# A change to a kernel

A Trainium2 kernel in raw Bass. Each change is traced through the code before it is run; then its result is given, and at the end why.

## The inputs

From the reference program:

~~~python
D_MODEL = 1024
BATCH = 1
SEQ = 256
DEPTH = 1
D_MIX = 512
N_BRANCH = 3
GLA_HEADS = 4
GLA_DK = 64
GLA_DV = 128
GLA_RANK = 16
GLA_TAU = 16.0
GLA_CHUNK = 64
POOL_WINDOWS = (2, 4, 8, 16)
POOL_GROUPS = 4
POOL_GC = D_MIX // POOL_GROUPS
MOBA_HEADS = 8
MOBA_DH = D_MIX // MOBA_HEADS
MOBA_BLOCK = 256
MOBA_TOPK = 3
MOBA_QBLOCK = 128
D_FF = -(-8 * D_MODEL // (3 * 256)) * 256
EPS = 1e-6
NEG = -1e30
IN_SIZES = (GLA_HEADS * GLA_DK, GLA_HEADS * GLA_DK, GLA_HEADS * GLA_DV, GLA_RANK,
            GLA_HEADS * GLA_DV, D_MIX, D_MIX, D_MIX, D_MIX, N_BRANCH * D_MODEL)
D_IN = sum(IN_SIZES)
CHUNK = 64
NEG_BIG = -1e30
HG_HEADS = 8
HG_DK = 128
HG_DV = 128
HG_QK = HG_HEADS * HG_DK
HG_W = HG_HEADS * HG_DV
ML_HEADS = 4
ML_DQK = 128
ML_DV = 256
ML_CONV = 4
ML_QK = ML_HEADS * ML_DQK
ML_W = ML_HEADS * ML_DV
MB_HEADS = 16
MB_P = 64
MB_GROUPS = 4
MB_N = 128
MB_CONV = 4
MB_W = MB_HEADS * MB_P
MB_CONV_DIM = MB_W + 2 * MB_GROUPS * MB_N
D_FF_2 = 2816
FFN_CONV = 3
def setup_inputs(seed=0):
    out = dict(first_inputs(seed))
    for name, value in second_inputs(seed + 1).items():
        if name != "x":
            out[name + "_2"] = value
    return out
def setup_inputs(seed=0):
    import zlib
    import numpy as np
    out = dict(_drawn_inputs(seed))
    spreads = {}
    factors = {'hg_norm_g_2': 7.161,
     'ml_conv_b_2': 8.0,
     'ml_norm_g_2': 7.109,
     'mb_conv_b_2': 6.664,
     'mb_d_2': 4.949,
     'mb_norm_g_2': 3.735,
     'ffn_conv_b_2': 6.475,
     'norm2_g_2': 5.228}
    for name, (base, spread) in spreads.items():
        noise = np.random.default_rng([zlib.crc32(name.encode()), seed]).standard_normal(out[name].shape)
        drawn = base * np.exp(spread * noise) if base else spread * noise
        out[name] = jnp.asarray(drawn.astype(out[name].dtype))
    for name, factor in factors.items():
        out[name] = (out[name] * factor).astype(out[name].dtype)
    return out
~~~

## The kernel

This version passes the check below. Parts that the changes do not touch are left out, as marked.

~~~python
import concourse.bass as bass
from concourse import mybir
from contextlib import ExitStack
import numpy as np
F32 = mybir.dt.float32
F32R = mybir.dt.float32r
I32 = mybir.dt.int32
ACT = mybir.ActivationFunctionType
ALU = mybir.AluOpType
AX = mybir.AxisListType
T = 256
D = 1024
KT = D // 128
FF = 2816
FT = FF // 128
PW = 2048
EPS = 1e-6
NEG = -1e30
RING = 3
# ... lines 20 to 28 left out
POST_GAIN = {1: 32, 3: 32, 6: 12}
# ... lines 30 to 69 left out
PAIR = dict(enumerate(PAIRS1)) | {BLK2 + n: s for n, s in enumerate(PAIRS2)}
W_GLA, W_MOBA, W_BRANCH, W_OUT = (6, 8), (14, 12), (26, 6), (32, 4)
W_START = (0, 6)
W_HGRN, W_MLSTM, W_SSD, W_BRANCH2, W_OUT2 = (
    (BLK2 + first, n) for first, n in ((0, 24), (24, 16), (40, 20), (60, 4), (64, 4)))
# ... lines 75 to 88 left out
CIDENT, CLEVEL = 0, 128
# ... lines 90 to 93 left out
def constants():
# ... lines 95 to 99 left out
    for n, half in enumerate(LEVELS[3:]):
# ... lines 101 to 106 left out
    for g, w in enumerate((2, 4, 8, 16)):
# ... lines 108 to 118 left out
def program(nc, ctx, stream, xt, cols, consts, masks, g1w, g2w, poolw, rows_w, rows, gains, out):
# ... lines 120 to 122 left out
    def S(name):
        if name not in sems:
            sems[name] = ctx.enter_context(nc.semaphore(name))
        return sems[name]
    raw = sb("raw", [128, RING, PW])
    whi = sb("whi", [128, RING, PW], F32R)
    wlo = sb("wlo", [128, RING, PW], F32R)
    X = sb("X", [128, 2, D])
# ... lines 131 to 136 left out
    P = sb("P", [128, POOL_TILES, T])
    C = sb("C", [128, NCONST])
    CR = sb("CR", [128, 276], F32R)
# ... lines 140 to 144 left out
    RF = sb("RF", [128, 384], F32R)
# ... lines 146 to 149 left out
    pp = [ctx.enter_context(nc.psum_tensor(f"pp{i}", [128, 512], F32)) for i in range(RING)]
    pm = ctx.enter_context(nc.psum_tensor("pm", [128, 5 * 512], F32))
    arrived = [S(f"weights_arrived{i}") for i in range(RING)]
    hi_ready, lo_ready, pair_done = (S(n) for n in ("hi_ready", "lo_ready", "pair_done"))
    conv_started = S("conv_started")
    ident = C[:, CIDENT:CIDENT + 128]
    def col(name, i=0):
        return PC[:, COLS[name] + i:COLS[name] + i + 1]
    CHUNKS = [(0, 0), (0, 1), (1, 0), (1, 1)]
    def scaled(h, c):
        return P[:, OUT + 4 * h + 2 * c:OUT + 4 * h + 2 * c + 2, :].rearrange("p a t -> p (a t)")
    def chunk(h, c):
        return X[:, h, c * 512:c * 512 + 512]
    block = ctx.enter_context(nc.Block())
    @block.sync
    def _(sp):
        def load(p, slot):
            src = stream[p] if isinstance(p, int) else stream[bass.ds(p, 1), :, :].rearrange("a p n -> p (a n)")
            sp.dma_start(raw[:, slot, :], src).then_inc(arrived[slot], 16)
# ... lines 169 to 176 stand in the diff
        for name, dst, src in (("G1W", G1W, g1w), ("G2W", G2W, g2w), ("PLW", PLW, poolw), ("RW", RW, rows)):
            sp.dma_start(dst[:, :], src).then_inc(S(f"loaded_{name}"), 16)
        whole = (NPAIRS - RING) // RING
        with sp.Fori(1, 1 + whole) as i:
            for slot in range(RING):
                sp.wait_ge(lo_ready, i * RING + (slot + 1 - RING))
                load(i * RING + slot, slot)
# ... lines 184 to 191 stand in the diff
        return pm[:, n * 512:(n + 1) * 512]
    def split_hi(act, p, slot, turn):
        act.wait_ge(arrived[slot], turn * 16 + 16)
        if not isinstance(p, int) or p >= RING:
            act.wait_ge(pair_done, p - (RING - 1))
        act.activation(whi[:, slot, :], raw[:, slot, :], ACT.Copy).then_inc(hi_ready, 1)
    def split_lo(dve, p, slot):
        dve.wait_ge(hi_ready, p + 1)
# ... lines 200 to 205 stand in the diff
        return done
    def first_pair(pe, slot, rewrite):
        for need, passes in (("x_hi", ((whi, XH), (wlo, XH))), ("x_lo", ((whi, XL),))):
# ... lines 209 to 214 stand in the diff
                        done = pe.matmul(pp[slot][:, half * 256:half * 256 + 256], w[:, slot, at:at + 128], x[:, k, :],
                                         start=need == "x_hi" and k == 0 and half == 0 and w is whi,
# ... lines 217 to 223 stand in the diff
        w = [t[:, slot, :] for t in (whi, wlo)]
        if form == "BR1":
            q = p - (FFN1 - 10)
            for g in range(4):
                br = (4 * q + g) % 3
                dst = (pp[slot][:, g * 256:g * 256 + 256] if g < 2
                       else bank(slot)[:, (g - 2) * 256:(g - 2) * 256 + 256])
                for k in range(4):
                    y = [Y[:, 8 * part + br * 4 + k if br < 2 else 16 + 8 * part + k, :] for part in range(2)]
                    at = (g * 4 + k) * 128
                    done = three_passes(pe, dst, [u[:, at:at + 128] for u in w], y, k == 0, k == 3)
            done.then_inc(pair_done, 1)
# ... lines 236 to 240 left out
        for half in range(2):
            for k in range(KT):
# ... lines 243 to 250 left out
                done = three_passes(pe, dst, lhs, rhs, k == 0, k == KT - 1)
        done.then_inc(pair_done, 1)
    def out_pair(pe, p, slot, n, rewrite):
        kh, c = divmod(n, 2)
        pe.wait_ge(lo_ready, p + 1)
# ... lines 256 to 259 left out
        order = [(kq, h) for kq in range(4) for h in range(2)] if kh == 0 else [(kq, h) for h in range(2) for kq in range(4)]
        for kq, h in order:
            k = 4 * kh + kq
            if h == 0 and k % 2 == 0:
                pe.wait_ge(S("x_hi"), 4 * rewrite + k // 2 + 1)
                pe.wait_ge(S("x_lo"), 4 * rewrite + k // 2 + 1)
            done = token_passes(pe, acc(h, c), slot, k, h, kq * 512, k == 0, k == KT - 1)
            if kh == 1 and kq == 3 and h == 0:
                done.then_inc(S("acc_done"), 1)
        done.then_inc(pair_done, 1)
    def token_passes(pe, dst, slot, k, h, at, first, last):
        t = slice(h * 128, h * 128 + 128)
        pe.matmul(dst, XH[:, k, t], whi[:, slot, at:at + 512], start=first, stop=False, skip_group_check=True)
        pe.matmul(dst, XH[:, k, t], wlo[:, slot, at:at + 512], start=False, stop=False, skip_group_check=True)
        return pe.matmul(dst, XL[:, k, t], whi[:, slot, at:at + 512], start=False, stop=last, skip_group_check=True)
    def evac_act(act, p, spec):
        form, kind, at, arg = spec
# ... lines 277 to 279 left out
        if kind == "copy":
            act.activation(P[:, at:at + 2, :], ps[:, :].rearrange("p (a t) -> p a t", a=2), ACT.Copy,
                           scale=arg).then_inc(S("act_taken"), 1)
        elif kind == "tanh":
            act.activation(P[:, at:at + 2, :], ps[:, :].rearrange("p (a t) -> p a t", a=2), ACT.Tanh,
                           scale=arg).then_inc(S("act_taken"), 1)
        elif kind == "copyA":
            act.activation(P[:, at:at + arg + 1:arg, :], ps[:, :].rearrange("p (a t) -> p a t", a=2),
                           ACT.Copy).then_inc(S("act_taken"), 1)
        elif kind == "conv":
            for h in range(2):
                act.activation(P[:, at + h, :], ps[:, h * 256:h * 256 + 256], ACT.Identity,
                               bias=col("conv_b", arg + h), scale=col("conv_w", 72 + arg + h)).then_inc(conv_started, 1)
    dve_count = {"conv": 0}
    def evac_dve(dve, p, spec):
        form, kind, at, arg = spec
        ps = pp[p % RING]
        own = (S("dve_taken"), taken(p)[1])
        if kind == "conv":
# ... lines 299 to 301 left out
            for k in (2, 1, 0):
                lag = 3 - k
                for h in range(2):
                    if before[h]:
                        settled(dve, before[h])
                    i = dve.scalar_tensor_tensor(P[:, at + h, lag:], ps[:, h * 256:h * 256 + 256 - lag],
                                                 col("conv_w", 24 * k + arg + h), P[:, at + h, lag:],
                                                 ALU.mult, ALU.add)
                    if (k, h) == (0, 1):
                        i.then_inc(S("dve_taken"), 1)
                    else:
                        before[h] = mark(dve, i)
            settled(dve, before[0])
            dve.wait_ge(*own)
        elif kind == "mix2":
# ... lines 317 to 320 left out
            dve.scalar_tensor_tensor(dst, P[:, g:g + 2, :], 1.0, flat, ALU.add, ALU.mult).then_inc(S("dve_taken"), 1)
            if arg:
                dve.wait_ge(*own)
                i = dve.tensor_tensor(HF[:, 2 * at:2 * at + 2, :], HF[:, 2 * at:2 * at + 2, :], P[:, g:g + 2, :], ALU.add)
# ... lines 325 to 328 left out
        elif kind == "mix1":
            dve.wait_ge(pair_done, p + 1)
            groups = [divmod(4 * at + g, 3) for g in range(4)]
            for g, (m, br) in enumerate(groups):
# ... lines 333 to 335 left out
                i = dve.scalar_tensor_tensor(P[:, gt, :] if br else HF[:, m, :], P[:, gt, :], 1.0, src, ALU.add, ALU.mult)
                if g == 3:
                    i.then_inc(S("dve_taken"), 1)
                else:
                    last = mark(dve, i)
            settled(dve, last)
            for g, (m, br) in enumerate(groups):
                if g == 3:
                    dve.wait_ge(*own)
                if br:
                    i = dve.tensor_tensor(HF[:, m, :], HF[:, m, :], P[:, GATE1 + 8 * br + m, :], ALU.add)
# ... lines 347 to 350 left out
    def wait_evac(eng, p, of=("act_taken", "dve_taken")):
# ... lines 352 to 360 left out
    def mark(eng, ins):
        name = "chain_" + chains["names"][id(eng)]
        chains[name] = chains.get(name, 0) + 1
        ins.then_inc(S(name), 1)
        return chains[name]
    def settled(eng, n):
        eng.wait_ge(S("chain_" + chains["names"][id(eng)]), n)
    def link(eng, ins):
        settled(eng, mark(eng, ins))
    class Stream:
# ... lines 371 to 373 left out
        def start(self):
            for p in range(2):
                if self.who == "act":
                    split_hi(self.eng, p, p, 0)
                elif self.who == "dve":
                    split_lo(self.eng, p, p)
        def ahead(self, p):
            if p + 2 < NPAIRS:
                if self.who == "act":
                    split_hi(self.eng, p + 2, (p + 2) % RING, (p + 2) // RING)
                elif self.who == "dve":
                    split_lo(self.eng, p + 2, (p + 2) % RING)
        def evac(self, p):
            if p in PAIR:
                if self.who == "act":
                    evac_act(self.eng, p, PAIR[p])
                elif self.who == "dve":
                    evac_dve(self.eng, p, PAIR[p])
        def go(self, n=1):
            for _ in range(n):
# ... lines 394 to 396 left out
                if self.who == "pe" and PAIR[p][0] == "T":
                    out_pair(self.eng, p, p % RING, PAIR[p][2], self.rewrite)
                elif self.who == "pe":
# ... lines 400 to 402 left out
                    pair_matmuls(self.eng, p, p % RING, PAIR[p][0], self.rewrite)
                    self.rewrite = None
                else:
                    self.ahead(p)
                    if p > self.first:
                        self.evac(p - 1)
                self.p += 1
        def window(self, first, n, rewrite=None):
            assert self.p == first, (self.p, first)
            self.first, self.stop, self.rewrite = first, first + n, rewrite
# ... lines 413 to 416 left out
    def acc(h, c):
        return bank(3 + h - 2 * c)
    ORDER_OUT = [(0, 0), (1, 0), (0, 1), (1, 1)]
    ORDER_DOWN = CHUNKS
    def wait_acc(eng, use, n):
        last = (FFN1, BLK2, FFN2, NPAIRS)[use]
        if use in (0, 2):
            if n % 2:
                eng.wait_ge(pair_done, last if n == 3 else last - 1)
            else:
                eng.wait_ge(S("acc_done"), (0, 2, 5, 7)[use] + n // 2 + 1)
        elif n == 3:
            eng.wait_ge(pair_done, last)
        else:
            eng.wait_ge(S("acc_done"), (0, 2, 5, 7)[use] + n + 1)
# ... lines 432 to 439 stand in the diff
            elif loaded:
                act.wait_ge(S(f"x_loaded{h}"), 16)
            else:
                act.wait_ge(S("x_updated"), updated + i + 1)
            if i >= 2:
# ... lines 445 to 452 stand in the diff
                act.activation(stat(n, 6 + h), stat(n, 2 * h + 1), ACT.Sqrt, bias=stat(n, 4 + h), scale=1.0 / D)\
                   .then_inc(S("norm_rms"), 1)
    def norm_bias(dve, n, h, i):
        dve.wait_ge(S("norm_partial"), 4 * n + i + 1)
        dve.tensor_scalar(stat(n, 4 + h), stat(n, 2 * h), 1.0 / D, EPS, ALU.mult, ALU.add).then_inc(S("norm_bias"), 1)
# ... lines 458 to 488 stand in the diff
            for j in range(k, k + 2):
                i = dve.scalar_tensor_tensor(XL[:, j, :], turned(j), col(gain, j), XH[:, j, :].bitcast(F32), ALU.mult, ALU.subtract)
            i.then_inc(S("x_lo"), 1)
    def keep_dve(dve, gain):
        for j in range(KT):
            i = dve.tensor_scalar(HF[:, j, :], turned(j), col(gain, j), None, ALU.mult)
# ... lines 495 to 506 stand in the diff
        for j in range(KT):
            if j % 2 == 0:
                act.wait_ge(S("x_turned"), 4 * r + j // 2 + 1)
            i = act.activation(XH[:, j, :], turned(j), ACT.Identity, scale=col(gain, j))
            if j % 2:
                i.then_inc(S("x_hi"), 1)
    def load_sqrt(act):
        link(act, act.activation(SC[:, 123:124], SC[:, 125:126], ACT.Sqrt))
    rewrites = {0: 0, 2: 2, 4: 3, 5: 5}
    mixes = {1: 1, 2: 4}
    def lo_part(dve, base, k, scale=1.0):
        dve.wait_ge(S("x_hi"), base + k // 2 + 1)
        dve.scalar_tensor_tensor(XL[:, k:k + 2, :], HF[:, k:k + 2, :], scale, XH[:, k:k + 2, :].bitcast(F32),
                                 ALU.mult, ALU.subtract).then_inc(S("x_lo"), 1)
    def mix_act(act, b, k):
        act.wait_ge(S(f"mixed_ready{b}"), k + 2 if b == 1 else k // 2 + 1)
        act.activation(XH[:, k:k + 2, :], HF[:, k:k + 2, :], ACT.Copy, scale=0.5).then_inc(S("x_hi"), 1)
    eps1, eps4, one, eps16 = (SC[:, 127:128], SC[:, 126:127], SC[:, 125:126], SC[:, 124:125])
    def token_sum(pe, dst, tile, u, first=True, last=True):
        return pe.matmul(dst, tile[:, u * 128:u * 128 + 128], one, start=first, stop=last, skip_group_check=True)
    def spread_columns(pe, dst, cols):
        for u in range(2):
            i = pe.matmul(dst[:, u * 128:u * 128 + 128], cols[:, u:u + 1].to_broadcast([128, 128]), ident, start=True, stop=True)
        return i
    def words(tile, start, n):
        return P[:, :, :].rearrange("p a t -> p (a t)")[:, tile * T + start:tile * T + start + n]
# ... lines 533 to 536 left out
    def gated(r):
        if r == 0:
            return dict(nt=2, hp=2, dk=64, q=P[:, GQ:GQ + 2, :], k=P[:, GK:GK + 2, :], b=HF[:, 0:2, :], d=HF[:, 2:4, :],
                        z=(HF[:, 4:6, :], HF[:, 6:8, :]), s=HF[:, 4:6, :], l=HF[:, 2:4, :], A=34, o=GQ, r=GR, v=lambda v, h: words(GV + 2 * v, h * 128, 128),
                        scale=1.0 / 16, y=0, gain="gla_norm")
        h0 = 4 * (r - 1)
        return dict(nt=4, hp=1, dk=128, q=P[:, HQ + h0:HQ + h0 + 4, :], k=P[:, HK:HK + 4, :] if r == 1 else U[:, 6:10, :], b=P[:, HFG + h0:HFG + h0 + 4, :],
                    d=HF[:, 0:4, :], z=(HF[:, 4:8, :], U[:, 10:14, :]), s=HF[:, 4:8, :] if r == 1 else P[:, LQ:LQ + 4, :],
                    l=HF[:, 0:4, :] if r == 1 else P[:, LK:LK + 4, :], A=None, o=HQ + h0, r=HG + h0,
                    v=lambda v, h: words(HI + 4 * v, (h0 + h) * 128, 128), scale=1.0, y=h0, gain="hg_norm")
# ... lines 547 to 549 left out
        at = score_slot(g, h) * 384
# ... lines 551 to 554 left out
    def gated_a(g):
        return words(g["A"], 0, 1536) if g["A"] is not None else U[:, 0:6, :].rearrange("p a t -> p (a t)")
    def level_mask(n, dt):
        at = CLEVEL + FINE.index(n) * 32
# ... lines 559 to 570 left out
    def spread_diagonal(eng, copy, r, blocks):
        A = gated_a(gated(r)).rearrange("p (h j t) -> p h j t", h=4, j=3)
        for j in blocks:
            at = slice(32 * j, 32 * j + 32)
# ... lines 575 to 578 left out
    def taken_scores(eng, r, n):
        if n in COPIED:
            eng.wait_ge(S("scores_copied"), 3 * r + COPIED.index(n) + 1)
        else:
            eng.wait_ge(S("scores_masked"), 6 * r + FINE.index(n) + 1)
    def gated_pe(pe, r, st):
# ... lines 585 to 590 left out
        for n in range(9):
# ... lines 592 to 603 left out
            for h in range(4):
                tile, j = divmod(h, g["hp"])
                rows = slice(j * g["dk"], (j + 1) * g["dk"])
                slot = score_slot(g, h)
                if n == 1:
                    i = pe.matmul(scores(r, 1)[:, slot, :], lhs[rows, tile, 0:128],
                                  rhs[rows, tile, 128:256], start=True, stop=True)
                    continue
# ... lines 612 to 646 left out
    def gated_tanh_act(act, r):
        g = gated(r)
        act.activation(g["s"], g["q"], ACT.Tanh, scale=0.5).then_inc(S("hg_tanh"), 1)
        act.activation(g["k"], g["b"], ACT.Tanh, scale=0.5).then_inc(S("hg_tanh"), 1)
# ... lines 651 to 655 left out
    def gated_act(act, r, st):
        def exponentials(n, r=r):
# ... lines 658 to 663 left out
            act.activation(z[:, :, half:], d[:, :, half:], ACT.Exp, scale=g["scale"]).then_inc(S("gated_exp"), 1)
            act.activation(z[:, :, :half], d[:, :, :half], ACT.Exp, scale=-g["scale"]).then_inc(S("gated_exp"), 1)
# ... lines 666 to 690 left out
        act.activation(GD(g), P[:, g["r"]:g["r"] + 4, :], ACT.Tanh, scale=0.5).then_inc(S("gated_r_tanh"), 1)
# ... lines 692 to 701 left out
        act.activation(SC[:, 72:80], bank(2)[:, 0:8], ACT.Sqrt, bias=eps4, scale=4.0 / 128).then_inc(S("gated_rms"), 1)
# ... lines 703 to 706 left out
        act.activation(Y[:, g["y"]:g["y"] + 4, :], P[:, g["o"]:g["o"] + 4, :], ACT.Copy).then_inc(S("gated_y_hi"), 1)
# ... lines 708 to 735 left out
    def gated_dve(dve, r, st):
# ... lines 737 to 753 left out
        def differences(n, g=g):
            half = LEVELS[n]
            b, d = blocks(g["b"], half), blocks(g["d"], half)
            dve.tensor_tensor(d, b, b[:, :, half - 1:half].to_broadcast(list(b.shape)), ALU.subtract).then_inc(S("gated_diff_ready"), 1)
# ... lines 758 to 784 left out
        link(dve, dve.scalar_tensor_tensor(o, o, col(g["gain"]), GD(g), ALU.mult, ALU.mult))
# ... lines 786 to 789 left out
        dve.reciprocal(SC[:, 80:88], SC[:, 72:80]).then_inc(S("gated_rsqrt"), 1)
# ... lines 791 to 835 left out
    def moba_act(act, st):
        st.go(1)
        for n in range(10):
# ... lines 839 to 846 left out
            if 1 <= n < 9:
# ... lines 848 to 851 left out
                act.activation(turned_probs(h), bank(2)[:, 0:384], ACT.Copy).then_inc(S("moba_turned_copied"), 1)
# ... lines 853 to 860 left out
    def pool_dve(dve, g):
# ... lines 862 to 871 left out
        dve.tensor_tensor(u, s, u, ALU.subtract).then_inc(S("pool_p"), 1)
        dve.wait_ge(S("pool_p"), g + 1)
    def moba_dve(dve, st):
        st.go(1)
        for n in range(10):
            if n < 8:
# ... lines 878 to 881 left out
                dve.scalar_tensor_tensor(p, C[:, CPAST:CPAST + 384], 2.0 ** -(n + 1), bank(n % 2)[:, 0:384],
                                         ALU.mult, ALU.add).then_inc(S("moba_biased"), 1)
# ... lines 884 to 897 left out
        for b in range(2):
            dve.wait_ge(S("moba_y_hi"), b + 1)
            dve.tensor_tensor(Y[:, 24 + 2 * b:26 + 2 * b, :], bank(3 + b).rearrange("p (a t) -> p a t", a=2),
                              Y[:, 16 + 2 * b:18 + 2 * b, :].bitcast(F32), ALU.subtract).then_inc(S("y1_ready"), 1)
        for g in range(4):
            dve.wait_ge(S("pool_y_hi"), 2 * (g // 2) + 2)
            dve.scalar_tensor_tensor(Y[:, 12 + g, :], pm[:, g * 256:g * 256 + 256], col("pool_scale", g),
                                     Y[:, 4 + g, :].bitcast(F32), ALU.mult, ALU.subtract).then_inc(S("y1_ready"), 1)
# ... lines 906 to 919 left out
    def rows_act(act, st):
# ... lines 921 to 933 left out
        act.activation(SC[:, 0:8], bank(2)[:, 0:8], ACT.Copy).then_inc(S("columns_copied"), 1)
        act.activation(SC[:, 8:72], bank(3)[:, 0:64], ACT.Copy).then_inc(S("columns_copied"), 1)
        act.activation(SC[:, 112:120], bank(2)[:, 8:16], ACT.Exp, scale=-1.0).then_inc(S("exp_minus_m"), 1)
        act.wait_ge(S("rows_ready"), 1)
        for (hi, lo), src in SPREADS:
            for to, frm in SPREAD_COLUMNS:
                act.activation(RF[hi, to], src[:, frm], ACT.Copy).then_inc(S("spread_hi"), 1)
    def rows_dve(dve, st):
# ... lines 942 to 955 left out
        dve.tensor_tensor_scan(DR[:, 1, :], one[0:16].to_broadcast([16, 256]), DR[:, 3, :], 0.0, ALU.mult, ALU.add).then_inc(S("rows_ready"), 1)
        dve.wait_ge(S("rows_ready"), 1)
        st.go(1)
        for n, ((hi, lo), src) in enumerate(SPREADS):
            for u, (to, frm) in enumerate(SPREAD_COLUMNS):
                dve.wait_ge(S("spread_hi"), 2 * n + u + 1)
                dve.tensor_tensor(RF[lo, to], src[:, frm], RF[hi, to].bitcast(F32), ALU.subtract).then_inc(S("spread_lo"), 1)
# ... lines 963 to 1011 left out
    def mlstm_act(act, st):
        for b in range(2):
            if b == 0:
                act.wait_ge(S("gated_y_done"), 3)
            act.activation(HF[:, 4 * b:4 * b + 4, :], P[:, LQ + 4 * b:LQ + 4 * b + 4, :], ACT.Tanh, scale=0.5).then_inc(S("lm_tanh"), 1)
        for h in range(4):
# ... lines 1018 to 1032 left out
            act.activation(HF[:, 2 * h:2 * h + 2, :], o, ACT.Copy).then_inc(S("lm_h_copied"), 1)
# ... lines 1034 to 1036 left out
        act.activation(SC[:, 96:104], SC[:, 96:104], ACT.Sqrt, bias=eps4, scale=4.0 / 256).then_inc(S("lm_rms"), 1)
        st.go(W_MLSTM[0] + LAST_O + 2 - st.p)
        for b in range(2):
            act.wait_ge(S("lm_y"), b + 1)
            act.activation(Y[:, 16 + 4 * b:20 + 4 * b, :], HF[:, 4 * b:4 * b + 4, :], ACT.Copy).then_inc(S("lm_y_hi"), 1)
            st.go(1)
    def mlstm_dve(dve, st):
        for b in range(2):
            dve.wait_ge(S("lm_tanh"), b + 1)
            x = P[:, LQ + 4 * b:LQ + 4 * b + 4, :]
            dve.scalar_tensor_tensor(x, HF[:, 4 * b:4 * b + 4, :], 1.0, x, ALU.add, ALU.mult).then_inc(S("lm_silu"), 1)
# ... lines 1048 to 1072 left out
        for h in range(4):
# ... lines 1074 to 1076 left out
            if h % 2:
                b = h // 2
                t = HF[:, 4 * b:4 * b + 4, :]
                dve.scalar_tensor_tensor(t, P[:, LO + 4 * b:LO + 4 * b + 4, :], 1.0, t, ALU.add, ALU.mult).then_inc(S("lm_y"), 1)
# ... lines 1081 to 1083 left out
        for b in range(2):
            dve.wait_ge(S("lm_y_hi"), b + 1)
            dve.tensor_tensor(Y[:, 24 + 4 * b:28 + 4 * b, :], HF[:, 4 * b:4 * b + 4, :], Y[:, 16 + 4 * b:20 + 4 * b, :].bitcast(F32),
                              ALU.subtract).then_inc(S("lm_y_done"), 1)
# ... lines 1088 to 1136 left out
    def ssd_act(act, st):
        for n, at in enumerate((XB, XS, XZ)):
# ... lines 1139 to 1142 left out
            for b in range(2):
                act.activation(P[:, TMP + 4 * b:TMP + 4 * b + 4, :], P[:, at + 4 * b:at + 4 * b + 4, :], ACT.Tanh, scale=0.5).then_inc(S("mb_tanh"), 1)
        for g in range(4):
            act.wait_ge(S("mb_bc"), g + 1)
            act.activation(cb_words(g), bank(g % 2)[:, 0:384], ACT.Copy, scale=0.25).then_inc(S("mb_cb"), 1)
        act.wait_ge(S("mb_silu"), 6)
        for n in range(4):
            v, q = divmod(n, 2)
            act.wait_ge(S("mb_xtp"), n + 1)
            act.activation(words(TMP, v * 1024 + q * 512, 512), bank(2 + n % 2), ACT.Copy).then_inc(S("mb_xt"), 1)
        for h in range(16):
# ... lines 1154 to 1162 left out
            act.activation(e, e, ACT.Exp, scale=-1.0).then_inc(S("mb_exp"), 1)
# ... lines 1164 to 1169 left out
        act.activation(SM[0:4, 0:256], bank(4)[0:4, 0:256], ACT.Sqrt, bias=eps16[0:4], scale=1.0 / 256).then_inc(S("mb_rms"), 1)
        st.go(1)
        act.wait_ge(pair_done, Y0_READ)
        for b in range(2):
            act.wait_ge(S("mb_yn"), b + 1)
            act.activation(Y[:, 4 * b:4 * b + 4, :], P[:, XS + 4 * b:XS + 4 * b + 4, :], ACT.Copy).then_inc(S("mb_y_hi"), 1)
            st.go(1)
    def ssd_dve(dve, st):
        for n, at in enumerate((XB, XS, XZ)):
            for b in range(2):
                dve.wait_ge(S("mb_tanh"), 2 * n + b + 1)
                x = P[:, at + 4 * b:at + 4 * b + 4, :]
                dve.scalar_tensor_tensor(x, P[:, TMP + 4 * b:TMP + 4 * b + 4, :], 1.0, x, ALU.add, ALU.mult).then_inc(S("mb_silu"), 1)
# ... lines 1183 to 1187 left out
        for h in range(17):
# ... lines 1189 to 1198 left out
            if h and h % 2 == 0:
# ... lines 1200 to 1202 left out
                dve.scalar_tensor_tensor(x, x, col("mb_d", t), bank(2 + t % 2)[:, 0:256], ALU.mult, ALU.add).then_inc(S("mb_y"), 1)
# ... lines 1204 to 1208 left out
        dve.reciprocal(SM[0:4, 256:512], SM[0:4, 0:256]).then_inc(S("mb_rsqrt"), 1)
# ... lines 1210 to 1220 left out
        for b in range(2):
            dve.wait_ge(S("mb_y_hi"), b + 1)
            dve.tensor_tensor(Y[:, 8 + 4 * b:12 + 4 * b, :], P[:, XS + 4 * b:XS + 4 * b + 4, :], Y[:, 4 * b:4 * b + 4, :].bitcast(F32),
                              ALU.subtract).then_inc(S("mb_y_done"), 1)
    F0 = [FFN1, FFN2]
    def up_pe(pe, b, p, slot, g, rewrite=None):
        pe.wait_ge(lo_ready, p + 1)
# ... lines 1228 to 1232 left out
        for half in range(2):
            for k in range(KT):
                at = k * 256 + half * 128
                done = three_passes(pe, pp[slot][:, half * 256:half * 256 + 256], [u[:, slot, at:at + 128] for u in (whi, wlo)],
                                    [u[:, k, :] for u in (XH, XL)], k == 0, k == KT - 1)
        done.then_inc(pair_done, 1)
    def down_pe(pe, b, p, slot, j, parity):
        pe.wait_ge(lo_ready, p + 1)
        first = isinstance(j, int) and j == 0
        last = isinstance(j, int) and j == FT // 2 - 1
        if last:
            for h, c in ORDER_DOWN:
                for kk in range(2):
                    if (h, c) == (0, 0):
                        pe.wait_ge(S("hidden_ready"), FT * b + FT - 1 + kk)
                    done = hidden_passes(pe, acc(h, c), slot, 2 * parity + kk, h, kk * 1024 + c * 512, False, kk == 1)
                if (h, c) != (1, 1):
                    done.then_inc(S("acc_done"), 1)
            done.then_inc(pair_done, 1)
            return
        for kk in range(2):
            pe.wait_ge(S("hidden_ready"), 2 * j + (FT * b + 1 + kk))
            for h, c in ORDER_DOWN:
                done = hidden_passes(pe, acc(h, c), slot, 2 * parity + kk, h, kk * 1024 + c * 512, first and kk == 0, False)
        done.then_inc(pair_done, 1)
# ... lines 1258 to 1285 left out
    def act_turn(act, b, p, slot, turn, prev, late):
        if prev is not None:
# ... lines 1288 to 1292 left out
            if b == 0:
                act.activation(th, gate, ACT.Tanh, scale=0.5).then_inc(S("up_tanh"), 1)
            else:
                act.activation(cg, gate, ACT.Identity, bias=fcol("ffn_conv_b", g), scale=fcol("ffn_conv_w", g + 88)).then_inc(S("up_conv"), 1)
                act.activation(cu, value, ACT.Identity, bias=fcol("ffn_conv_b", g + 22), scale=fcol("ffn_conv_w", g + 110)).then_inc(S("up_conv"), 1)
        if turn is not None:
            split_hi(act, p + 2, slot, turn)
        if prev is not None:
            if b:
                act.wait_ge(S("up_taps"), 3 * g + 3)
                act.activation(th, cg, ACT.Tanh, scale=0.5).then_inc(S("up_tanh"), 1)
            act.wait_ge(S("up_product"), n)
            act.activation(Y[:, par, :], pr, ACT.Copy).then_inc(S("hidden_hi"), 1)
    def dve_turn(dve, b, p, slot, turn, prev, late):
        if prev is not None:
# ... lines 1308 to 1311 left out
            if b:
                dve.wait_ge(S("up_conv"), 2 * g + 2)
                for k in (1, 0):
                    lag = 2 - k
                    for c, src, off in ((cg, gate, 0), (cu, value, 22)):
                        if k == 0:
                            dve.wait_ge(S("up_taps"), 3 * g + (2 if off else 1))
                        i = dve.scalar_tensor_tensor(c[:, lag:], src[:, 0:256 - lag], fcol("ffn_conv_w", g + (44 * k + off)),
                                                     c[:, lag:], ALU.mult, ALU.add)
                        i.then_inc(S("up_taken" if k == 0 and off else "up_taps"), 1)
        if late is not None:
            g2, par2 = late
            dve.wait_ge(S("hidden_hi"), g2 + (FT * b + 1))
            dve.tensor_tensor(Y[:, 4 + par2, :], temps(par2 % 2)[1], Y[:, par2, :].bitcast(F32), ALU.subtract)\
               .then_inc(S("hidden_ready"), 1)
        if turn is not None:
            split_lo(dve, p + 2, slot)
        if prev is not None:
# ... lines 1330 to 1332 left out
            dve.scalar_tensor_tensor(pr, th, 1.0, cg if b else gate, ALU.add, ALU.mult).then_inc(S("up_gated"), 1)
            dve.wait_ge(S("up_gated"), n)
            dve.scalar_tensor_tensor(pr, pr, 0.5, cu if b else value, ALU.mult, ALU.mult).then_inc(S("up_product"), 1)
    def ffn_side(eng, b, turn_fn):
        f = F0[b]
        def turn(n, g=None, late=None):
            at = f + n + 2
            turn_fn(eng, b, f + n, at % RING, at // RING if at < NPAIRS and n < 32 else None,
                    None if g is None else (g, (f + n - 1) % RING, g % 4), None if late is None else (late, late % 4))
# ... lines 1342 to 1346 left out
        with eng.Fori(0, 4) as i:
            for j, (g, late) in enumerate(((None, 3), (4, None), (5, 4), (None, 5), (6, None), (7, 6))):
                n = 5 + j
                at = f + n + 2
                turn_fn(eng, b, i * 6 + (f + n), at % RING, i * 2 + at // RING,
                        None if g is None else (i * 4 + g, (f + n - 1) % RING, g % 4),
                        None if late is None else (i * 4 + late, late % 4))
# ... lines 1354 to 1358 left out
    def _(pe):
        st = Stream(pe, "pe")
        pe.wait_ge(S("consts_loaded"), 16)
# ... lines 1362 to 1396 left out
        pe.wait_ge(S("masks_rounded"), 3)
# ... lines 1398 to 1414 left out
        st.window(*W_BRANCH2)
        pe.wait_ge(S("mb_y_done"), 2)
        st.finish()
        st.window(*W_OUT2, 4)
        st.finish()
        turn_pe(pe, 3)
        ffn_pe(pe, 1, 5)
    @block.scalar
    def _(act):
        st = Stream(act, "act")
# ... lines 1425 to 1431 stand in the diff
        st.window(*W_START)
        st.go(3)
        act.wait_ge(S("g1_ready"), 1)
        act.activation(SM[0:16, 0:256], bank(4)[0:16, 0:256], ACT.Copy).then_inc(S("g1_copied"), 1)
        st.finish()
        st.window(*W_GLA)
        wait_evac(act, W_GLA[0] - 1)
        act.wait_ge(S("tables_loaded"), 16)
        act.wait_ge(S("masks_loaded"), 16)
        act.activation(CR[:, 0:128], C[:, CIDENT:CIDENT + 128], ACT.Copy).then_inc(S("masks_rounded"), 1)
        act.activation(CR[:, 128:256], P[:, MASKS, 0:128], ACT.Copy).then_inc(S("masks_rounded"), 1)
        act.activation(CR[:, 256:276], C[:, CSEL:CSEL + 20], ACT.Copy).then_inc(S("masks_rounded"), 1)
# ... lines 1444 to 1459 left out
        load_sqrt(act)
        act.dma_start(words(ROWS_W, 0, KT * 68), rows_w).then_inc(S("rows_w_loaded"), 16)
        act.dma_start(words(POST_GAIN[1], 0, D), gains[0]).then_inc(S("gain_loaded"), 16)
        st.window(*W_OUT)
        st.go(3)
        norm_act(act, 1, use=0)
        norm_act(act, 2, updated=0)
        turn_act(act, 2, 1, "norm_ffn_pre")
        st.finish()
        act.dma_start(words(POST_GAIN[3], 0, D), gains[1]).then_inc(S("gain_loaded"), 16)
        ffn_side(act, 0, act_turn)
        norm_act(act, 3, use=1)
        norm_act(act, 4, updated=4)
        turn_act(act, 4, 2, "norm1_g")
        split_hi(act, BLK2 + 1, (BLK2 + 1) % RING, (BLK2 + 1) // RING)
# ... lines 1475 to 1493 left out
        ssd_act(act, st)
        st.finish()
        st.window(*W_BRANCH2)
        st.go(3)
        mix_act(act, 2, 0)
        st.go(1)
        mix_act(act, 2, 2)
        st.finish()
        mix_act(act, 2, 4)
        mix_act(act, 2, 6)
# ... lines 1504 to 1515 stand in the diff
        for n, v in ((127, EPS), (126, 4 * EPS), (125, 1.0), (124, 16 * EPS)):
            dve.memset(SC[:, n:n + 1], v).then_inc(S("scalars_set"), 1)
        zeros = HF[:, 0:2, :].rearrange("p a t -> p (a t)")[:, 0:384]
        link(dve, dve.memset(zeros, 0.0))
# ... lines 1520 to 1530 stand in the diff
        st.window(*W_START)
        st.finish()
        st.window(*W_GLA)
        wait_evac(dve, W_GLA[0] - 1)
        dve.wait_ge(S("tables_loaded"), 16)
        gated_gates_dve(dve, 0)
        gated_decay_dve(dve, 0, slice(0, 2))
        gated_dve(dve, 0, st)
        st.finish()
        st.window(*W_MOBA)
# ... lines 1541 to 1555 left out
        scale_dve(dve, 2)
# ... lines 1557 to 1560 left out
        scale_dve(dve, 4)
        turn_lo(dve, 4, "norm1_g")
        split_lo(dve, BLK2 + 1, (BLK2 + 1) % RING)
# ... lines 1564 to 1575 left out
        gated_decay_dve(dve, 1, slice(0, 4))
# ... lines 1577 to 1585 left out
        wait_evac(dve, W_SSD[0] - 1)
        ssd_dve(dve, st)
        st.finish()
        st.window(*W_BRANCH2)
        st.go(3)
        lo_part(dve, 4 * mixes[2], 0, 0.5)
        st.go(1)
        lo_part(dve, 4 * mixes[2], 2, 0.5)
        st.finish()
        lo_part(dve, 4 * mixes[2], 4, 0.5)
# ... lines 1596 to 1615 stand in the diff
    s = np.empty((NPAIRS, 128, PW), np.float32)
    n = 0
    def put(a):
        nonlocal n
        s[n] = a
        n += 1
    def span(w, start, width):
        for c in range(start, start + width, 256):
            put(pair_columns(w, slice(c, c + 256)))
    def tokens(w):
        for kh in range(2):
            for c in range(2):
                put(w[kh * 512:kh * 512 + 512, c * 512:c * 512 + 512].reshape(4, 128, 512).transpose(1, 0, 2).reshape(128, PW))
    w = i["w_in"][0]
    q, k, v, g1, r, u, mq, mk, mv, gates = np.cumsum([0, 256, 256, 512, 16, 512, 512, 512, 512, 512]).tolist()
    for start, width in ((q, 256), (k, 256), (r, 512), (v, 512), (mq, 512), (mk, 512), (mv, 512), (u, 512), (gates, 3072)):
        span(w, start, width)
# ... lines 1633 to 1638 left out
    def ffn(gate, up, down):
        def one(g):
            put(np.concatenate([gate[:, g * 128:g * 128 + 128].reshape(KT, 128, 128),
                                up[:, g * 128:g * 128 + 128].reshape(KT, 128, 128)], 2).transpose(1, 0, 2).reshape(128, PW))
        def two(j):
            put(down[j * 256:j * 256 + 256].reshape(2, 128, 1024).transpose(1, 0, 2).reshape(128, PW))
# ... lines 1645 to 1655 left out
    for start, width in (*((at + 512 * half, 512) for half in range(2) for at in (hf, hq)),
                         *((at + 512 * half, 512) for half in range(2) for at in (hi, hg)), (lqk, 1024), (lv, 1024),
                         *(((xbc if what == "x" else lo) + 256 * j, 256) for what, j in SSD_ORDER), (z, 1024)):
        span(w, start, width)
    for b, name in enumerate(("w_br_hg_2", "w_br_ml_2", "w_br_mb_2")):
# ... lines 1661 to 1677 left out
def kernel(**inputs):
# ... lines 1679 to 1687 left out
    rows_w = np.zeros((D, 68), np.float32)
    rows_w[:, 0:16], rows_w[:, 32:36], rows_w[:, 64:68] = w2[:, 10248:10264], w2[:, 6144:6148], w2[:, 6148:6152]
    arrays = {
        "stream": weight_stream(i),
        "xt": np.ascontiguousarray(i["x"][0].reshape(2, 128, D).transpose(1, 0, 2)),
# ... lines 1693 to 1700 left out
        "gains": np.ascontiguousarray(np.broadcast_to(np.stack([i["norm_mix_post"][0], i["norm_ffn_post"][0], i["final_g_2"]])[:, None, :], (3, 128, D))),
# ... lines 1702 to 1704 left out
    out = nc.dram_tensor("out", (128, 2, D), F32, kind="ExternalOutput").ap()
    build(nc, *aps, out)
    r = run_bass_kernel_spmd(nc, [arrays], core_ids=[0]).results[0]["out"]
    return np.ascontiguousarray(r.reshape(128, 2, D).transpose(1, 0, 2).reshape(1, T, D))
~~~

## The check

Each version is built for the chip and then run in the instruction-level simulator with its race detector on. The run must end, and the outputs must be finite and agree with the reference within bounds. A version can fail by a data race, a semaphore race, a deadlock, NaN or inf, wrong values, a read of memory that it has not written, or a refusal by the build. The simulator fills memory that was never written with NaN and refuses most reads of bytes that still belong to an earlier tile.

## Change 1, to the kernel above

~~~diff
--- before.py
+++ after.py
@@ -169,8 +169,10 @@
         for h in range(2):
             sp.dma_start(X[:, h, :], xt[:, h, :]).then_inc(S(f"x_loaded{h}"), 16)
         sp.dma_start(C[:, 0:CLEVEL], consts[:, 0:CLEVEL]).then_inc(S("consts_loaded"), 16)
+        sp.dma_start(raw[:, 0, 0:PW // 2], stream[0, :, 0:PW // 2]).then_inc(S("first_arrived"), 16)
         sp.dma_start(PC[:, :], cols).then_inc(S("cols_loaded"), 16)
-        for p in range(RING):
+        sp.dma_start(raw[:, 0, PW // 2:], stream[0, :, PW // 2:]).then_inc(arrived[0], 16)
+        for p in range(1, RING):
             load(p, p)
         sp.dma_start(C[:, CLEVEL:], consts[:, CLEVEL:]).then_inc(S("tables_loaded"), 16)
         sp.dma_start(P[:, MASKS, 0:128], masks).then_inc(S("masks_loaded"), 16)
@@ -184,8 +186,8 @@
         for p in range(RING * (1 + whole), NPAIRS):
             sp.wait_ge(lo_ready, p - RING + 1)
             load(p, p % RING)
-        for n, (h, c) in enumerate(CHUNKS):
-            sp.wait_ge(S("result_ready"), n + 1)
+        for h, c in CHUNKS:
+            sp.wait_ge(S(f"result_ready{h}{c}"), 1)
             sp.dma_start(out[:, h, c * 512:c * 512 + 512], scaled(h, c)).then_inc(S("result_stored"), 16)
         sp.wait_ge(S("result_stored"), 64)
     def bank(n):
@@ -200,6 +202,15 @@
         if not isinstance(p, int) or p >= RING:
             dve.wait_ge(pair_done, p - (RING - 1))
         dve.tensor_tensor(wlo[:, slot, :], raw[:, slot, :], whi[:, slot, :].bitcast(F32), ALU.subtract).then_inc(lo_ready, 1)
+    def first_hi(act):
+        act.wait_ge(S("first_arrived"), 16)
+        act.activation(whi[:, 0, 0:PW // 2], raw[:, 0, 0:PW // 2], ACT.Copy).then_inc(S("first_hi_ready"), 1)
+        act.wait_ge(arrived[0], 16)
+        act.activation(whi[:, 0, PW // 2:], raw[:, 0, PW // 2:], ACT.Copy).then_inc(hi_ready, 1)
+    def first_lo(dve):
+        for ready, done, at in ((S("first_hi_ready"), S("first_lo_ready"), slice(0, PW // 2)), (hi_ready, lo_ready, slice(PW // 2, PW))):
+            dve.wait_ge(ready, 1)
+            dve.tensor_tensor(wlo[:, 0, at], raw[:, 0, at], whi[:, 0, at].bitcast(F32), ALU.subtract).then_inc(done, 1)
     def three_passes(pe, dst, lhs, rhs, first, last, **kw):
         for n, (a, b) in enumerate(((lhs[0], rhs[0]), (lhs[0], rhs[1]), (lhs[1], rhs[0]))):
             done = pe.matmul(dst, a, b, start=first and n == 0, stop=last and n == 2, **kw)
@@ -209,6 +220,8 @@
             for k in range(KT):
                 if k % 2 == 0:
                     pe.wait_ge(S(need), 4 * rewrite + k // 2 + 1)
+                if rewrite == 0 and need == "x_hi" and k % 4 == 0:
+                    pe.wait_ge(lo_ready if k else S("first_lo_ready"), 1)
                 for half in range(2):
                     at = k * 256 + half * 128
                     for w, x in passes:
@@ -217,7 +230,8 @@
                                          stop=need == "x_lo" and k == KT - 1, skip_group_check=True)
         done.then_inc(pair_done, 1)
     def pair_matmuls(pe, p, slot, form, rewrite=None):
-        pe.wait_ge(lo_ready, p + 1)
+        if rewrite != 0:
+            pe.wait_ge(lo_ready, p + 1)
         if rewrite is not None:
             first_pair(pe, slot, rewrite)
             return
@@ -432,8 +446,10 @@
     def stat(n, i):
         at = 88 + 10 * (n % 3) + i
         return SC[:, at:at + 1]
-    def norm_act(act, n, use=None, loaded=False, updated=None):
-        order = CHUNKS if use is None else (ORDER_OUT if use in (0, 2) else ORDER_DOWN)
+    def norm_act(act, n, use=None, loaded=False, updated=None, order=None):
+        order = order or (CHUNKS if use is None else (ORDER_OUT if use in (0, 2) else ORDER_DOWN))
+        if n in (3, 6):
+            load_sqrt(act)
         for i, (h, c) in enumerate(order):
             if use is not None:
                 wait_acc(act, use, i)
@@ -445,8 +461,6 @@
                 act.wait_ge(S("norm_partial"), 4 * n + i - 1)
             act.activation(P[:, SQ + 2 * (i % 2):SQ + 2 + 2 * (i % 2), :].rearrange("p a t -> p (a t)"), acc(h, c) if use is not None else chunk(h, c),
                            ACT.Square, accum_out=stat(n, 2 * h + c)).then_inc(S("norm_partial"), 1)
-            if i == 0 and use in (1, 3):
-                load_sqrt(act)
             if c == 1:
                 act.wait_ge(S("norm_partial"), 4 * n + i + 1)
                 act.wait_ge(S("norm_bias"), 2 * n + h + 1)
@@ -458,31 +472,58 @@
     def norm_scale(dve, n, h):
         dve.wait_ge(S("norm_rms"), 2 * n + h + 1)
         link(dve, dve.reciprocal(stat(n, 8 + h), stat(n, 6 + h)))
+    def post_gain(dve, n, use, h, c):
+        dve.wait_ge(S("norm_partial"), 4 * n + (ORDER_OUT if use in (0, 2) else ORDER_DOWN).index((h, c)) + 1)
+        gain = words(POST_GAIN[n], 0, D)[:, c * 512:c * 512 + 512]
+        return mark(dve, dve.tensor_tensor(scaled(h, c), acc(h, c), gain, ALU.mult))
+    def post_add(dve, n, h, gained):
+        for c in range(2):
+            settled(dve, gained[c])
+            dve.scalar_tensor_tensor(chunk(h, c), scaled(h, c), stat(n, 8 + h), chunk(h, c), ALU.mult, ALU.add)\
+               .then_inc(S("x_updated"), 1)
     def post_dve(dve, n, use):
-        gain = words(POST_GAIN[n], 0, D)
         dve.wait_ge(S("gain_loaded"), 16 * (n // 2 + 1))
-        written = {}
-        for i, (h, c) in enumerate(ORDER_OUT if use in (0, 2) else ORDER_DOWN):
-            dve.wait_ge(S("norm_partial"), 4 * n + i + 1)
-            written[h, c] = mark(dve, dve.tensor_tensor(scaled(h, c), acc(h, c), gain[:, c * 512:c * 512 + 512], ALU.mult))
-            if c == 0:
-                norm_bias(dve, n, h, i)
-                continue
-            norm_scale(dve, n, h)
-            settled(dve, written[h, 1])
-            for k in range(2):
-                dve.scalar_tensor_tensor(chunk(h, k), scaled(h, k), stat(n, 8 + h), chunk(h, k), ALU.mult, ALU.add)\
-                   .then_inc(S("x_updated"), 1)
-    def add_dve(dve, use):
-        for i, (h, c) in enumerate(CHUNKS):
-            wait_acc(dve, use, (ORDER_OUT if use in (0, 2) else ORDER_DOWN).index((h, c)))
-            dve.tensor_tensor(chunk(h, c), chunk(h, c), acc(h, c), ALU.add).then_inc(S("x_updated"), 1)
+        if use == 0:
+            first = [post_gain(dve, n, use, 0, 0)]
+            norm_bias(dve, n, 0, 0)
+            second = [post_gain(dve, n, use, 1, 0)]
+            norm_bias(dve, n, 1, 1)
+            first.append(post_gain(dve, n, use, 0, 1))
+            norm_scale(dve, n, 0)
+            post_add(dve, n, 0, first)
+            second.append(post_gain(dve, n, use, 1, 1))
+        else:
+            first = [post_gain(dve, n, use, 0, 0)]
+            norm_bias(dve, n, 0, 0)
+            first.append(post_gain(dve, n, use, 0, 1))
+            norm_scale(dve, n, 0)
+            post_add(dve, n, 0, first)
+            norm_bias(dve, n, 1, 2)
+            second = [post_gain(dve, n, use, 1, 0), post_gain(dve, n, use, 1, 1)]
+        norm_scale(dve, n, 1)
+        post_add(dve, n, 1, second)
+    def add_dve(dve, use, h, c):
+        wait_acc(dve, use, (ORDER_OUT if use in (0, 2) else ORDER_DOWN).index((h, c)))
+        dve.tensor_tensor(chunk(h, c), chunk(h, c), acc(h, c), ALU.add).then_inc(S("x_updated"), 1)
+    def diagonal_scale(dve, n, h):
+        norm_scale(dve, n, h)
+        dve.tensor_scalar(scale_of(h), ident, stat(n, 8 + h), None, ALU.mult).then_inc(S("x_scaled"), 1)
     def scale_dve(dve, n):
         for h in range(2):
             norm_bias(dve, n, h, 2 * h)
-            norm_scale(dve, n, h)
-            for c in range(2):
-                dve.tensor_scalar(scaled(h, c), chunk(h, c), stat(n, 8 + h), None, ALU.mult).then_inc(S("x_scaled"), 1)
+            diagonal_scale(dve, n, h)
+    def last_gain(dve, h, c):
+        dve.wait_ge(S("x_updated"), 12 + 2 * h + c + 1)
+        dve.tensor_tensor(scaled(h, c), chunk(h, c), words(POST_GAIN[6], c * 512, 512), ALU.mult).then_inc(S("last_gained"), 1)
+    def last_scale_dve(dve, h, c):
+        dve.wait_ge(S("last_gained"), 2 * h + c + 1)
+        dve.tensor_scalar(scaled(h, c), scaled(h, c), stat(6, 8 + h), None, ALU.mult).then_inc(S(f"result_ready{h}{c}"), 1)
+    def last_scale_act(act, h, c):
+        act.wait_ge(S("last_gained"), 2 * h + c + 1)
+        act.wait_ge(S("last_scales"), h + 1)
+        act.activation(scaled(h, c), scaled(h, c), ACT.Copy, scale=stat(6, 8 + h)).then_inc(S(f"result_ready{h}{c}"), 1)
+    def scale_of(h):
+        return P[:, 44, h * 128:h * 128 + 128]
     def turn_lo(dve, n, gain):
         for k in range(0, KT, 2):
             dve.wait_ge(S("x_hi"), 4 * rewrites[n] + k // 2 + 1)
@@ -495,12 +536,20 @@
         i.then_inc(S("h_kept"), 1)
     def turned(j):
         return bank(1 + j // 2)[:, (j % 2) * 256:(j % 2) * 256 + 256]
+    def idle_passes(pe, tile, width, n):
+        for _ in range(n):
+            pe.matmul(bank(0)[:, 0:width], tile[:, 0:128], tile[:, 0:width], start=True, stop=True)
+    IDLE_PASSES = {0: (RF, 384, 18), 1: (CR, 256, 27), 2: (CR, 256, 27), 3: (CR, 256, 8)}
     def turn_pe(pe, r):
+        if r == 0:
+            pe.wait_ge(S("scalars_set"), 5)
+        elif r == 1:
+            pe.wait_ge(S("masks_rounded"), 2)
+        idle_passes(pe, *IDLE_PASSES[r])
         for h in range(2):
+            pe.wait_ge(S("x_scaled"), 2 * r + h + 1)
             for j in range(KT):
-                if j % 4 == 0:
-                    pe.wait_ge(S("x_scaled"), 4 * r + 2 * h + j // 4 + 1)
-                i = pe.transpose(turned(j)[:, h * 128:h * 128 + 128], scaled(h, j // 4)[:, (j % 4) * 128:(j % 4) * 128 + 128], ident)
+                i = pe.matmul(turned(j)[:, h * 128:h * 128 + 128], X[:, h, j * 128:j * 128 + 128], scale_of(h), start=True, stop=True)
                 if h == 1 and j % 2:
                     i.then_inc(S("x_turned"), 1)
     def turn_act(act, n, r, gain):
@@ -1425,7 +1474,7 @@
         act.wait_ge(S("scalars_set"), 5)
         load_sqrt(act)
         norm_act(act, 0, loaded=True)
-        split_hi(act, 0, 0, 0)
+        first_hi(act)
         act.wait_ge(S("cols_loaded"), 16)
         turn_act(act, 0, 0, "norm_mix_pre")
         split_hi(act, 1, 1, 0)
@@ -1504,12 +1553,14 @@
         load_sqrt(act)
         st.window(*W_OUT2)
         st.go(3)
-        norm_act(act, 5, updated=8)
+        norm_act(act, 5, updated=8, order=ORDER_OUT)
         turn_act(act, 5, 3, "norm2_g")
         st.finish()
         act.dma_start(words(POST_GAIN[6], 0, D), gains[2]).then_inc(S("gain_loaded"), 16)
         ffn_side(act, 1, act_turn)
         norm_act(act, 6, updated=12)
+        last_scale_act(act, 0, 1)
+        last_scale_act(act, 1, 1)
     @block.vector
     def _(dve):
         st = Stream(dve, "dve")
@@ -1520,11 +1571,9 @@
         dve.tensor_copy(RF[:, :], zeros).then_inc(S("scalars_set"), 1)
         dve.memset(gated_a(gated(0)), 0.0).then_inc(S("scores_cleared"), 1)
         dve.wait_ge(S("consts_loaded"), 16)
+        scale_dve(dve, 0)
+        first_lo(dve)
         dve.wait_ge(S("cols_loaded"), 16)
-        for h in range(2):
-            dve.wait_ge(S(f"x_loaded{h}"), 16)
-        scale_dve(dve, 0)
-        split_lo(dve, 0, 0)
         turn_lo(dve, 0, "norm_mix_pre")
         split_lo(dve, 1, 1)
         keep_dve(dve, "norm_mix_pre")
@@ -1596,20 +1645,36 @@
         lo_part(dve, 4 * mixes[2], 6, 0.5)
         st.window(*W_OUT2)
         st.go(3)
-        add_dve(dve, 2)
-        scale_dve(dve, 5)
+        add_dve(dve, 2, 0, 0)
+        add_dve(dve, 2, 1, 0)
+        norm_bias(dve, 5, 0, 0)
+        norm_bias(dve, 5, 1, 1)
+        add_dve(dve, 2, 0, 1)
+        add_dve(dve, 2, 1, 1)
+        diagonal_scale(dve, 5, 0)
+        diagonal_scale(dve, 5, 1)
         turn_lo(dve, 5, "norm2_g")
         st.finish()
         ffn_side(dve, 1, dve_turn)
-        add_dve(dve, 3)
         dve.wait_ge(S("gain_loaded"), 48)
-        gain = words(POST_GAIN[6], 0, D)
-        for h in range(2):
-            norm_bias(dve, 6, h, 2 * h)
-            norm_scale(dve, 6, h)
-            for c in range(2):
-                dve.scalar_tensor_tensor(scaled(h, c), chunk(h, c), stat(6, 8 + h), gain[:, c * 512:c * 512 + 512], ALU.mult, ALU.mult)\
-                   .then_inc(S("result_ready"), 1)
+        add_dve(dve, 3, 0, 0)
+        last_gain(dve, 0, 0)
+        add_dve(dve, 3, 0, 1)
+        norm_bias(dve, 6, 0, 0)
+        last_gain(dve, 0, 1)
+        add_dve(dve, 3, 1, 0)
+        dve.wait_ge(S("norm_rms"), 13)
+        dve.reciprocal(stat(6, 8), stat(6, 6)).then_inc(S("last_scales"), 1)
+        dve.wait_ge(S("last_scales"), 1)
+        last_scale_dve(dve, 0, 0)
+        add_dve(dve, 3, 1, 1)
+        norm_bias(dve, 6, 1, 2)
+        last_gain(dve, 1, 0)
+        last_gain(dve, 1, 1)
+        dve.wait_ge(S("norm_rms"), 14)
+        dve.reciprocal(stat(6, 9), stat(6, 7)).then_inc(S("last_scales"), 1)
+        dve.wait_ge(S("last_scales"), 2)
+        last_scale_dve(dve, 1, 0)
 def pair_columns(w, cols):
     return w[:, cols].reshape(KT, 128, 256).transpose(1, 0, 2).reshape(128, PW)
 def weight_stream(i):
~~~

### Trace

1. Hunks in order.
- SP start: slot 0's load splits into `raw[:, 0, 0:1024]` on `first_arrived` and `raw[:, 0, 1024:]` on `arrived[0]`; the load loop covers p=1,2.
- SP end: `result_ready` becomes four semaphores.
- `first_hi`, `first_lo`: halves of `whi`/`wlo` slot 0.
- `first_pair`, `pair_matmuls`: `lo_ready` wait moved for rewrite 0.
- `norm_act`: `order` argument; `load_sqrt` moved to the start for n=3, 6.
- `post_dve`, `add_dve`, `scale_dve` rewritten; `last_*` helpers added; `scale_of(h)` is 128 columns of `P[:, 44]`.
- `turn_pe`: idle matmuls into bank 0, then `X` times a diagonal; `x_scaled` is two per turn.
- ACT and DVE streams: reordered start, n=5 and n=6.

2. Slot 0. `arrived[0]` still reaches 16 for p=0, so p=3 with turn 1 waits for 32 as before. The first ACT half waits `first_arrived` 16, the second `arrived[0]` 16. Each is one DMA alone on its semaphore at that value: SP reissues slot 0 only after `lo_ready` 1. Could that reload overwrite half one while it is read? `lo_ready` 1 comes from DVE's second subtract. The Trainium skill calls the VectorE queue strict FIFO, and the first subtract is ahead of it. ACT's reads precede through `first_hi_ready` and `hi_ready`. The reload is ordered.

3. `hi_ready` and `lo_ready` each gain exactly one for p=0, so `split_lo(dve, 1, 1)` still waits for 2. PE at rewrite 0: k=0..3 reads columns 0 to 1023, since `at` for k=3, half 1 is 896 and ends at 1024. It waits `first_lo_ready`. At k=4, `at`=1024 and `lo_ready` 1 is waited. The `x_lo` pass reads only `whi`, already covered. For later pairs `rewrite` is None or nonzero, so `rewrite != 0` keeps the wait.

4. Startup cycle? ACT runs `norm_act(0)`, which needs `norm_bias` 1 and 2, both from `scale_dve(0)`. DVE waits partial 1, then rms 1, then partial 3, then rms 2; ACT issues these in that order. `first_lo` needs `first_hi`, which needs DMAs only. Each side advances.

5. Removed waits: DVE no longer waits `x_loaded`. `scale_dve(0)` now reads `ident` and stats, not X; `consts_loaded` is waited just above. PE reads X instead. The path is DMA to `x_loaded{h}` on ACT, both squares for h, `norm_rms`, DVE, `x_scaled`, PE. For h=1 it needs `x_scaled` 2. That path covers the moved read.

6. Turn arithmetic: `out[f,t]` is the sum over tokens of X[token,f] times diagonal[token,t], giving X[t,f]·s[t]. Shapes are 128 by 128, both F32, into PSUM F32. Each matmul has start and stop, so clearing a bank's bits loses no data, matching the skill's PSUM note about nonaccumulating writes packed into one bank. Counts: turns 0,1,2 from `scale_dve(0,2,4)`, turn 3 from two `diagonal_scale(5)`; waits 1,2 / 3,4 / 5,6 / 7,8 agree.

7. Is it safe to overwrite banks 1 to 4? In turns 1 and 2 the diagonals follow all of `post_dve` on DVE, and ACT's squares of acc precede the rms it posts. In turn 3 all four `add_dve` calls precede the first diagonal. Closed by those program positions and `x_scaled`.

8. Who else owns `P[:, 44]`? The values of OUT, SQ, MASKS and ROWS_W stand in left-out lines. `gated_a` of round 0 covers 34 to 39 and POST_GAIN 32 to 35, so printed numbers show no overlap. If 44 lay in OUT, `scaled` is no longer written by `scale_dve`, and its other uses precede or follow each turn. An overlap with SQ or MASKS cannot be shown.

9. Idle passes: RF is 384 wide and fully written by the fifth `scalars_set`; CR columns 0:256 come from the first two `masks_rounded` increments. Bank 0 is outside acc (3,4,1,2) and `turned` (1 to 4). Could DVE still read bank 0 for mix1? `out_pair` before turn 1 waited every `x_hi` of rewrite 1, and `mix_act` waited `mixed_ready1`, which follows the mixing. Turn 2 follows an FFN whose matmuls use `pp` and banks 1 to 4. Turn 3 follows `mb_y_done` 2, after the SSD's bank reads. The order holds.

10. `post_dve` n=1: partials 5,6,7,8 follow (0,0),(1,0),(0,1),(1,1). DVE waits 5, posts bias 3, waits 6, posts bias 4, waits 7, then rms 3; ACT needed partial 7 and bias 3. It then takes partial 8 and rms 4. `x_updated` goes in CHUNKS order, as `norm_act(2)` reads. For n=3: partials 13, 14, rms 7, then 15, bias 8, partial 16, rms 8. `settled` covers each product before its add, and `link` each reciprocal.

11. n=5: adds post `x_updated` 9,10 for (0,0),(1,0), the order ACT now follows. Biases wait partials 21 and 22, posted by those squares. At i=2, ACT waits partial 23, bias 11; at i=3, 24 and 12. The bias semaphore count reaches 12 before the last two adds, so no cycle forms.

12. n=6: add (0,0) gives 13; `last_gain(0,0)` waits its own 13. Add (0,1) gives 14; bias 13 waits partial 25; ACT at i=1 posts rms 13. DVE adds (1,0), giving 15, then waits rms 13 and posts `last_scales` 1. Add (1,1) gives 16; bias 14 waits partial 27, needing `x_updated` 15. `last_gained` runs 1,2,3,4 and rms 14 follows. ACT scales (0,1) at `last_gained` 2 and `last_scales` 1, and (1,1) at 4 and 2; DVE takes the others. SP waits each chunk's own semaphore, so two producing engines cannot satisfy each other's wait.

13. Operand check: ACT.Copy with a [128,1] `scale`. The skill states that scale may be a per-partition pointer; it mentions Copy operand handling without forbidding this. The passing code uses pointer scale with Identity only, so builder acceptance is not fully shown. `load_sqrt` writes SC column 123, while stats lie in 88 to 117.

14. Weighing: every counted wait agrees and no unordered access appears. The riskiest new access is PE's direct read of X and the diagonal in tile 44; `pe.wait_ge(S("x_scaled"), 2 * r + h + 1)` orders it. Residual risk lies in tile 44's unseen neighbours and the Copy scale operand. The forecast is a pass.

Verdict before the run: it passes the check (chance of passing: 80 in 100).

### Result

The version passed the check. It also gave the right result on a Trainium2 chip.

## Why change 1 passed

A near version failed with a data race:

~~~text
RaceCondition: Single-core race (core 0)
READ(C) without proper synchronization with prior op WRITE(C) that updates consts_loaded to 16, but this READ only waited on consts_loaded >= 0. The prior op is SDMA packets on HWDGE queue of SP (qSPDynamicHW) engines 0,1,2,3,4,5,6,7,8,9,10,11,12,13,14,15 (#2 on engine 0).
Prior Instruction I-55 :  SP DMACopy out=[dt.float32@C_set:[[819, 128], [1, 128]]] in=[dt.float32@consts_set:[[819, 128], [1, 128]]] queue=qSPDynamicHW mode=Copy oob_is_err=True cce_op=AluOpType.bypass single_packet=False ant_dge_precooked=True  update:S[consts_loaded]+=16
[cut]
~~~

From that version to this one:

~~~diff
--- before.py
+++ after.py
@@ -1571,4 +1571,5 @@
         dve.tensor_copy(RF[:, :], zeros).then_inc(S("scalars_set"), 1)
         dve.memset(gated_a(gated(0)), 0.0).then_inc(S("scores_cleared"), 1)
+        dve.wait_ge(S("consts_loaded"), 16)
         scale_dve(dve, 0)
         first_lo(dve)
~~~

The easiest break is `C`. The change makes the Vector engine read it at startup: `diagonal_scale` has `dve.tensor_scalar(scale_of(h), ident, stat(n, 8 + h), None, ALU.mult)`, and `ident` is `C[:, CIDENT:CIDENT + 128]`, bytes that SP loads by DMA. The old `scale_dve` read `chunk(h, c)`; the identity was an operand of PE's transpose, and PE waits on `consts_loaded` 16 itself.

The line that keeps it right is `dve.wait_ge(S("consts_loaded"), 16)` in front of `scale_dve(dve, 0)`. The near version lacks only that line. Its message names I-55, the 128-column write of `C` that raises `consts_loaded` to 16, and a READ that waited only for 0. The reader's instruction is cut; likely it is this `tensor_scalar`.

Nothing else on that path stands in for the wait. DVE waits on `norm_partial` and `norm_rms`, which show that `X` arrived through `x_loaded`, not that `C` did. The rule is in the Trainium skill's DMA page: completion is not FIFO per issuing engine, and only the full 16 means that a DMA's data landed. The message fits it here: the READ had waited on `consts_loaded` only for 0.

PE's reads of `X` and the diagonal follow `x_scaled`, 2·r+h+1. The near version on a chip: not run.

The trace in hindsight. The forecast was right. Step 5 decided it: it saw that `scale_dve(0)` now reads `ident` and closed that with the `consts_loaded` wait, though step 14 ranked `x_scaled` above it.

One step is false. Step 1, "`load_sqrt` moved to the start for n=3, 6": only n=3 is moved. The removed condition was `use in (1, 3)`, and `norm_act(act, 6, updated=12)` passes no `use`, so for n=6 the load is new.

Recounted and right: `x_scaled` 1 to 8, biases 11 and 12 for n=5, partials 25 and 27 and `x_updated` 13 to 16 for n=6.

Step 8 gives POST_GAIN as 32 to 35 and leaves out `POST_GAIN[6]`, which is at tiles 12 to 15; that does not touch 44 either. Step 8 (owners of tile 44) and step 9 (bank 0's earlier users) rested partly on left-out lines. The pass settles both for the simulator, and the builder's acceptance of the `scale` operand in step 13; the chip's result was right.

To carry over. When a change moves an operation to another engine and it now reads a DMA-loaded constant, check that the new engine is ordered after that DMA before the first read; its own wait for that DMA's own semaphore, at its full count, or for a signal that follows such a wait, is enough. A wait that proves only an earlier DMA's arrival does not cover it.
